# A change to a kernel

A Trainium2 kernel in Tile. Each change is traced through the code before it is run; then its result is given, and at the end why.

## The inputs

From the reference program:

~~~python
D_MODEL = 1024
BATCH = 1
SEQ = 512
DEPTH = 1
MIX_WIDTH = D_MODEL
CONV_WIDTH = MIX_WIDTH // 2
CONV_GROUPS = 8
CONV_K = 3
RET_WIDTH = MIX_WIDTH - CONV_WIDTH
RET_HEADS = 4
RET_HEAD_DIM = RET_WIDTH // RET_HEADS
RET_CHUNK = 128
ROPE_BASE = 10000.0
D_FF = 4 * D_MODEL
NORM_EPS = 1e-6
IN_COLS = 3 * CONV_WIDTH + 4 * RET_WIDTH
HEAD_DIM = 64
N_FOX_HEADS = 8
N_DSA_HEADS = 8
N_IDX_HEADS = 4
IDX_DIM = 64
TOPK_MAX = 256
Q_BLOCK = 128
N_BUCKETS = 32
MAX_DISTANCE = 128
D_FF_2 = 4 * D_MODEL
EPS = 1e-6
FOX_W = N_FOX_HEADS * HEAD_DIM
DSA_W = N_DSA_HEADS * HEAD_DIM
SPLIT_SIZES = [
    FOX_W, FOX_W, FOX_W,
    N_FOX_HEADS,
    DSA_W, DSA_W, DSA_W,
    N_IDX_HEADS * IDX_DIM,
    IDX_DIM,
    N_IDX_HEADS,
    D_MODEL, D_MODEL,
]
D_IN = int(sum(SPLIT_SIZES))
SPLIT_POINTS = [int(v) for v in np.cumsum(SPLIT_SIZES)[:-1]]
_drawn_inputs = setup_inputs
def setup_inputs(seed=0):
    out = dict(first_inputs(seed))
    for name, value in second_inputs(seed + 1).items():
        if name != "x":
            out[name + "_2"] = value
    return out
def setup_inputs(seed=0):
    import zlib
    import numpy as np
    out = dict(_drawn_inputs(seed))
    spreads = {}
    factors = {'ret_norm_g': 2.887,
     'g_norm1_2': 5.156,
     'b_forget_2': 7.234,
     'g_norm2_2': 3.928,
     'g_final_2': 2.906}
    for name, (base, spread) in spreads.items():
        noise = np.random.default_rng([zlib.crc32(name.encode()), seed]).standard_normal(out[name].shape)
        drawn = base * np.exp(spread * noise) if base else spread * noise
        out[name] = __import__('jax').numpy.asarray(drawn.astype(out[name].dtype))
    for name, factor in factors.items():
        out[name] = (out[name] * factor).astype(out[name].dtype)
    return out
~~~

## The kernel

This version passes the check below. Parts that the changes do not touch are left out, as marked.

~~~python
import numpy as np
import concourse.bass as bass
from concourse import mybir
F32 = mybir.dt.float32
F32R = mybir.dt.float32r
AF = mybir.ActivationFunctionType
OP = mybir.AluOpType
AX = mybir.AxisListType
S = 512
D = 1024
NT = S // 128
KT = D // 128
EPS = 1e-6
NEG = -1.0e30
LOWEST = -3.0e38
N_OUT = (1, S, D)
LAG = 3
WARM = 10
RATE = (0.55, 0.8)
VECS = [("norm1_g", 8), ("conv_w", 12), ("conv_norm_g", 4), ("norm2_g", 8), ("final_norm_g", 8),
        ("g_norm1_2", 8), ("g_norm2_2", 8), ("b_ada_2", 48)]
VOFF, _o = {}, 0
# ... lines 23 to 25 left out
NV = _o
def weight_groups():
    g = []
    def full(key, w, c0, n, r0=0):
        for j in range(n):
            g.append(((key, j), w, r0, 8, c0 + 256 * j, 256))
# ... lines 32 to 36 left out
        for key, c0 in (("cc", 512), ("ch", 1024), ("cb", 0)):
# ... lines 38 to 58 left out
    for up, down in (((0, 1), 0), ((2,), 1), ((3,), 2), ((), 3)):
        for c in up:
            full("m%d" % c, "w_mlp1_2", 1024 * c, 4)
        for hf in range(2):
            for kk in range(2):
                g.append((("o%d" % down, 2 * hf + kk), "w_mlp2_2", 1024 * down + 512 * kk, 4, 512 * hf, 512))
    return g
GROUPS = weight_groups()
GIDX = {k[0]: j for j, k in enumerate(GROUPS)}
def laid_out(inp):
# ... lines 69 to 75 left out
    out.update(k)
    w = np.empty((len(GROUPS), 128, 2048), np.float32)
    for j, (_, name, r0, nk, c0, nc_) in enumerate(GROUPS):
        w[j] = f[name][r0:r0 + 128 * nk, c0:c0 + nc_].reshape(nk, 128, nc_).transpose(1, 0, 2).reshape(128, 2048)
    out["wts"] = w
# ... lines 81 to 114 left out
def dap(ap, off, dims):
    return bass.AP(tensor=ap.tensor, offset=ap.offset + off, ap=dims)
class Kern:
    def __init__(self, nc, tc, I, out, dbg=None):
        self.nc, self.tc, self.I, self.out, self.dbg = nc, tc, I, out, dbg
        self.gdma, self.gsplit = {}, {}
        self.y, self.qkv, self.gates = {}, {}, {}
        self.pend = self.wait = None
        self.banks = []
    def S8(self, shape, dt=F32, name="s8t"):
        return self.s8.tile(shape, dt, tag="s8", name=name)
    def act(self, nk, dt, name):
        aps = []
        for t0 in range(0, nk, 4):
            t = self.S8([128, min(4, nk - t0), S], dt, name)
            aps += [t[:, j, :] for j in range(min(4, nk - t0))]
        return aps
    def W5(self, name, dt=F32, n=S):
        return self.wk.tile([128, n], dt, tag="w5", name=name)
    def X4(self, name, n=D):
        return self.wk.tile([128, n], F32, tag="x4", bufs=3, name=name)
    def P(self, tag, name):
        return self.ps.tile([128, S], F32, tag=tag, bufs={"M": 3, "A": 2, "B": 2, "C": 1}[tag], name=name)
    def small(self, n, name):
        return self.sm.tile([128, n], F32, tag="sm", name=name)
    def dump(self, name, aps):
        if self.dbg is None or name not in self.dbg:
            return
        for j, ap in enumerate(aps):
            self.nc.gpsimd.dma_start(self.dbg[name][j], ap if ap.dtype == F32 else ap.bitcast(F32))
    def col(self, name, j=0, n=1):
        o = VOFF[name] + j
        return self.V[:, o:o + n]
    def wdma(self, j):
        if j >= len(GROUPS) or j in self.gdma:
            return
        nk, ncol = GROUPS[j][3], GROUPS[j][5]
        if GROUPS[j][0] == ("qi", 0):
            raw = self.S8([128, nk, ncol], F32, "raw")
        else:
            raw = self.wp.tile([128, nk, ncol], F32, tag="raw", bufs=2, name="raw")
        self.nc.sync.dma_start(raw, self.I["wts"][j].rearrange("p (k c) -> p k c", k=nk))
        self.gdma[j] = raw
    def wsplit(self, j, part, parts=2, by_k=False):
        if j >= len(GROUPS):
            return
        nc = self.nc
        self.wdma(j)
        raw = self.gdma[j]
        nk, ncol = GROUPS[j][3], GROUPS[j][5]
        if j not in self.gsplit:
            if GROUPS[j][0] in (("rq", 0), ("qi", 0), ("m0", 0), ("m0", 1)):
                hi, lo = (self.S8([128, nk, ncol], F32R, "wqi") for _ in range(2))
            else:
                hi = self.wp.tile([128, nk, ncol], F32R, tag="whi", bufs=2, name="whi")
                lo = self.wp.tile([128, nk, ncol], F32R, tag="wlo", bufs=2, name="wlo")
            self.gsplit[j] = (hi, lo, set())
        hi, lo, done = self.gsplit[j]
        if (part, parts) in done:
            return
        done.add((part, parts))
        if by_k:
            ks = slice(part * nk // parts, (part + 1) * nk // parts)
            a, b, c = raw[:, ks, :], hi[:, ks, :], lo[:, ks, :]
        else:
            cs = slice(part * ncol // parts, (part + 1) * ncol // parts)
            a, b, c = raw[:, :, cs], hi[:, :, cs], lo[:, :, cs]
        if GROUPS[j][0][0] == "o3":
            g = self.gB[:, 0, GROUPS[j][4] + cs.start:GROUPS[j][4] + cs.stop]
            nc.vector.tensor_tensor(a, a, g.unsqueeze(1).to_broadcast([128, nk, cs.stop - cs.start]), op=OP.mult)
        nc.scalar.activation(b, a, AF.Copy)
        nc.vector.tensor_tensor(c, a, b.bitcast(F32), op=OP.subtract)
    def group(self, key):
        j = GIDX[key]
        for p in range(2):
            if j not in self.gsplit or len(self.gsplit[j][2]) < 2:
                self.wsplit(j, p)
        self.wdma(j + 1)
        return self.gsplit[j][0], self.gsplit[j][1]
    def mm3(self, ps, lh, ll, rh, rl, start, stop):
        mm = self.nc.tensor.matmul
        mm(ps, lh, rh, start=start, stop=False)
        mm(ps, lh, rl, start=False, stop=False)
        mm(ps, ll, rh, start=False, stop=stop)
    def tiles_T(self, cols, xh, xl, ts=slice(0, S), ks=None, part=(True, True), pss=None):
        nk = cols[0][0].shape[1]
        ks = list(range(nk)) if ks is None else ks
        n = ts.stop - ts.start
        if pss is None:
            pss = [self.P(self.banks.pop(0) if self.banks else "M" if j < 3 else "C", "mmps")[:, :n]
                   for j in range(len(cols))]
        for k in ks:
            for ps, (hi, lo, m) in zip(pss, cols):
                cs = slice(m * 128, (m + 1) * 128)
                self.mm3(ps, hi[:, k, cs], lo[:, k, cs], xh[k][:, ts], xl[k][:, ts],
                         part[0] and k == ks[0], part[1] and k == ks[-1])
        return pss
    def tile_N(self, ps, hi, lo, i, xh, xl, k0=0, nk=8, start=True, stop=True):
        mm = self.nc.tensor.matmul
        ts = slice(i * 128, (i + 1) * 128)
        for k in range(nk):
            mm(ps, xh[k0 + k][:, ts], hi[:, k, :], start=start and k == 0, stop=False)
            mm(ps, xl[k0 + k][:, ts], hi[:, k, :], start=False, stop=False)
            mm(ps, xh[k0 + k][:, ts], lo[:, k, :], start=False, stop=stop and k == nk - 1)
    def units_T(self, key, xh, xl, evac, m0=0):
        j = GIDX[key]
        nm = GROUPS[j][5] // 128
        def make(m):
            def mm():
                hi, lo = self.group(key)
                ps, = self.tiles_T([(hi, lo, m)], xh, xl)
                return lambda: evac(m0 + m, ps)
            return mm, [(j + 1, p) for p in range(2) if m == p * (nm // 2)], nm == 4
        return [make(m) for m in range(nm)]
    def units_N(self, key, xh, xl, evac):
        j = GIDX[key]
        def make(b):
            def mm():
                hi, lo = self.group(key)
                ps = self.P("M", "mmps")
                for t in range(2):
                    self.tile_N(ps[:, 256 * t:256 * t + 256], hi, lo, 2 * b + t, xh, xl)
                return lambda: evac(b, ps)
            return mm, [(j + 1, b)], False
        return [make(b) for b in range(2)]
    def later(self, f=None):
        if self.wait:
            self.wait()
        self.wait = f
    def flush(self):
        if self.pend:
            self.pend()
            self.pend = None
    def unit(self, u, front=None, fill=None, chain=None):
        if front:
            front()
        ev = u[0]()
        if chain:
            chain.chain_a()
        for j, p in u[1]:
            if p or chain:
                self.wsplit(j, p)
        if chain:
            chain.chain_b()
        self.flush()
        for j, p in u[1]:
            self.wsplit(j, p)
        if fill:
            fill()
        self.pend = ev
    def rstd(self, dst, ss, n, width, bias=EPS):
        ms = self.small(width, "ms")
        if isinstance(bias, float):
            self.nc.vector.tensor_scalar(ms, ss, 1.0 / n, bias, op0=OP.mult, op1=OP.add)
        else:
            self.nc.vector.scalar_tensor_tensor(ms, ss, 1.0 / n, bias, op0=OP.mult, op1=OP.add)
        self.nc.gpsimd.tensor_tensor(dst, ms, self.mhalf[:, :width], op=OP.pow)
    def colsum(self, ps1, sq, i):
        self.nc.tensor.matmul(ps1, sq[:, i * 128:(i + 1) * 128], self.ones[:, 0:1], start=True, stop=True)
    def hilo(self, hi, lo, src, scale=None):
        nc = self.nc
        if scale is None:
            nc.scalar.activation(hi, src, AF.Copy)
            nc.vector.tensor_tensor(lo, src, hi.bitcast(F32), op=OP.subtract)
        else:
            nc.scalar.mul(hi, src, scale)
            nc.vector.scalar_tensor_tensor(lo, src, scale, hi.bitcast(F32), op0=OP.mult, op1=OP.subtract)
    def bcast_cols(self, cols, tag, name):
        ps = self.P(tag, name)
        for i in range(cols.shape[1]):
            self.nc.tensor.transpose(ps[:, i * 128:(i + 1) * 128], cols[:, i:i + 1].to_broadcast([128, 128]),
                                     self.ident)
        return ps[:, :128 * cols.shape[1]]
    def norm_apply(self, items):
        nc = self.nc
        last = None
        for hi, lo, src, g, rB, shift in items:
            t = self.W5("na")[:, :src.shape[1]]
            nc.vector.scalar_tensor_tensor(t, src, g, rB, op0=OP.mult, op1=OP.mult)
            nc.scalar.activation(hi, t, AF.Identity, bias=shift)
            if last:
                last()
            last = lambda t=t, hi=hi, lo=lo, shift=shift: nc.vector.scalar_tensor_tensor(
                lo, t, shift, hi.bitcast(F32), op0=OP.add, op1=OP.subtract)
        last()
    def start(self):
        nc, I, cp = self.nc, self.I, self.cp
        self.ones = cp.tile([128, 128], F32, name="ones")
        nc.vector.memset(self.ones, 1.0)
        self.mhalf = cp.tile([128, 16], F32, name="mhalf")
        nc.vector.memset(self.mhalf, -0.5)
        warm = self.small(1, "warm")
        nc.scalar.activation(warm, self.ones[:, 0:1], AF.Tanh)
        if WARM:
            ps = self.P("A", "wu")
            for _ in range(WARM):
                nc.tensor.matmul(ps[:, :128], self.ones, self.ones, start=True, stop=True)
        C = cp.tile([128, NV + 258], F32, name="C")
        nc.gpsimd.dma_start(C, I["consts"])
        self.V, self.ident = C[:, :NV], C[:, NV:NV + 128]
        self.mask, self.ind = C[:, NV + 128:NV + 256], C[:, NV + 256:NV + 258]
        self.ht = [self.S8([128, 4, S], F32, "hT") for _ in range(2)]
        self.h = [self.ht[k // 4][:, k % 4, :] for k in range(KT)]
        raw, parts = [], []
        for g in range(2):
            raw.append(self.wp.tile([128, 8, 256], F32, tag="raw", bufs=2, name="raw"))
            parts.append(I["wts"][g].rearrange("p (k c) -> p k c", k=8))
            self.gdma[g] = raw[g]
        chunks = ((0, 1), (1, 2), (2, 4), (4, 6), (6, 8))
        for a, b in chunks:
            nc.sync.dma_start(raw[0][:, a:b, :], parts[0][:, a:b, :])
            nc.sync.dma_start(self.ht[a // 4][:, a % 4:a % 4 + b - a, :], I["x_t"][:, a:b, :])
            nc.sync.dma_start(raw[1][:, a:b, :], parts[1][:, a:b, :])
        self.rope = self.S8([128, 2, S], F32, "rope")
        nc.sync.dma_start(self.rope, I["k_rope"].rearrange("p (a s) -> p a s", a=2))
        ssq = self.W5("ssq1")
        uh, ul = self.act(KT, F32R, "uh"), self.act(KT, F32R, "ul")
        self.uh, self.ul = uh, ul
        pss = [self.P("MMMC"[j], "mmps") for j in range(4)]
        def square(k):
            if k == 0:
                nc.scalar.activation(ssq, self.h[k], AF.Square)
            else:
                sq = self.W5("sq1")
                nc.scalar.activation(sq, self.h[k], AF.Square)
                self.later(lambda: nc.vector.tensor_tensor(ssq, sq, ssq, op=OP.add))
        for a, b in chunks:
            for k in range(a, b):
                self.hilo(uh[k], ul[k], self.h[k], self.col("norm1_g", k))
                for g in range(2):
                    if k == a:
                        self.wsplit(g, a // (b - a), KT // (b - a), by_k=True)
                    hi, lo = self.gsplit[g][:2]
                    self.tiles_T([(hi, lo, 0), (hi, lo, 1)], uh, ul, ks=[k], part=(k == 0, k == 7),
                                 pss=pss[2 * g:2 * g + 2])
                    if (k, g) == (KT - 1, 0):
                        for q in range(KT - 1 - LAG, KT):
                            square(q)
                        self.later()
                        for p in range(2):
                            self.wsplit(2, p)
# ... lines 356 to 360 left out
    def stats1(self, ssq):
        nc, cp = self.nc, self.cp
        self.rs, self.rsh = cp.tile([128, 4], F32, name="rs1"), cp.tile([128, 4], F32, name="rsh1")
        ps = self.P("A", "st1")
        for i in range(NT):
            self.colsum(ps[:, i:i + 1], ssq, i)
        self.rstd(self.rs, ps[:, 0:4], D, 4)
        nc.vector.tensor_scalar(self.rsh, self.rs, 0.5, None, op0=OP.mult)
    def spread_rstd1(self):
        nc = self.nc
        pb = self.bcast_cols(self.rs, "A", "rB")
        self.rB, self.rBB = self.W5("rB"), self.W5("rBB")
        for a in range(2):
            nc.vector.tensor_tensor(self.rope[:, a, :], pb, self.rope[:, a, :], op=OP.mult)
        nc.scalar.copy(self.rB, pb)
        nc.vector.tensor_tensor(self.rBB, self.rB, self.rB, op=OP.mult)
# ... lines 377 to 386 left out
        def late_loads():
            nc.gpsimd.dma_start(self.dec, self.I["k_dec"].rearrange("p (h s) -> p h s", h=4))
            rg["b"] = self.W5("rgb")
            nc.gpsimd.dma_start(rg["b"], dap(self.I["ret_norm_g"], 0, [[0, 128], [1, S]]))
        def ev_rope(dst):
            def ev(m, ps):
                t1, t2 = self.W5("rp1"), self.W5("rp2")
                nc.scalar.copy(t2[0:64], ps[64:128])
                nc.scalar.copy(t2[64:128], ps[0:64])
                nc.vector.tensor_tensor(t1, ps, cosT, op=OP.mult)
                nc.vector.tensor_tensor(t2, t2, sinT, op=OP.mult)
                nc.vector.tensor_tensor(dst[m], t1, t2, op=OP.add)
            return ev
        def ev_v(g):
            def ev(b, ps):
                for t in range(2):
                    i = 2 * b + t
                    nc.scalar.mul(self.rv[:, i, g * 256:(g + 1) * 256], ps[:, 256 * t:256 * t + 256],
                                  self.rs[:, i:i + 1])
            return ev
        def ev_g(g):
            def ev(b, ps):
                cs = slice(g * 256, (g + 1) * 256)
                for t in range(2):
                    i = 2 * b + t
                    p = ps[:, 256 * t:256 * t + 256]
                    w = self.W5("th", n=256)
                    nc.scalar.activation(w, p, AF.Tanh, scale=self.rsh[:, i:i + 1])
                    nc.vector.scalar_tensor_tensor(w, w, 1.0, p, op0=OP.add, op1=OP.mult)
                    nc.vector.scalar_tensor_tensor(self.G[:, i, cs], w, self.rsh[:, i:i + 1], rg["b"][:, cs],
                                                   op0=OP.mult, op1=OP.mult)
            return ev
        def ev_cc(j, ps):
            t = self.W5("cp", n=S + 2)
            nc.vector.memset(t[:, 0:2], 0.0)
            nc.vector.tensor_tensor(t[:, 2:], ps, self.rBB, op=OP.mult)
            prod[j] = t
        def ev_ch(j, ps):
            t = prod.pop(j)
            nc.vector.tensor_tensor(t[:, 2:], ps, t[:, 2:], op=OP.mult)
            c = self.W5("cv")
            nc.vector.tensor_scalar(c, t[:, 0:S], self.col("conv_w", j), None, op0=OP.mult)
            nc.vector.scalar_tensor_tensor(c, t[:, 1:S + 1], self.col("conv_w", 4 + j), c, op0=OP.mult, op1=OP.add)
            nc.vector.scalar_tensor_tensor(c, t[:, 2:S + 2], self.col("conv_w", 8 + j), c, op0=OP.mult, op1=OP.add)
            nc.vector.tensor_tensor(c, c, self.rB, op=OP.mult)
            cv[j] = c
        csq = {}
        def ev_cb(j, ps):
            y = cv[j]
            nc.vector.tensor_tensor(y, ps, y, op=OP.mult)
            csq[j] = self.W5("csq")
            nc.scalar.activation(csq[j], y, AF.Square)
# ... lines 439 to 499 left out
        for key, ev in (("rv", ev_v), ("rg", ev_g)):
# ... lines 501 to 506 left out
        def plan(g, *slots):
            for n in slots:
                side.setdefault(n, []).append(lambda: next(g))
# ... lines 510 to 532 left out
    def ada_start(self):
        self.cB = self.X4("cB")
        self.nc.gpsimd.dma_start(self.cB, dap(self.I["c_2"], 0, [[0, 128], [1, D]]))
        self.adac = self.cp.tile([128, 48], F32, name="adacc")
        self.adaj = 0
        self.adaw = {}
    def ada_load(self, j):
        if j < 48:
            self.adaw[j] = self.X4("adaw")
            self.nc.gpsimd.dma_start(self.adaw[j], self.I["w_ada_t"][j])
# ... lines 543 to 555 left out
    def ada_end(self):
        nc = self.nc
        self.ada = self.cp.tile([128, 48], F32, name="ada")
        nc.vector.tensor_tensor(self.ada, self.adac, self.col("b_ada_2", 0, 48), op=OP.add)
        self.cg1 = self.cp.tile([128, 8], F32, name="cg1")
# ... lines 561 to 563 left out
        self.cg2 = self.cp.tile([128, 8], F32, name="cg2")
        nc.vector.scalar_tensor_tensor(self.cg2, self.ada[:, 32:40], 1.0, self.col("g_norm2_2", 0, 8),
                                       op0=OP.add, op1=OP.mult)
        self.gh = self.cp.tile([128, 8], F32, name="gh")
# ... lines 568 to 573 left out
        def ev(m, ps):
            h = self.h[m]
            nc.vector.tensor_tensor(h, ps, h, op=OP.add)
            self.hilo(self.u2h[m], self.u2l[m], h, self.col("norm2_g", m))
            if m == 0:
                nc.scalar.activation(self.ssq, h, AF.Square)
            else:
                sq = self.W5("sq")
                nc.scalar.activation(sq, h, AF.Square)
                nc.vector.tensor_tensor(self.ssq, sq, self.ssq, op=OP.add)
# ... lines 584 to 611 left out
    def l1_rstd2(self):
        nc = self.nc
        self.r2B = self.W5("r2B")
        ps = self.P("A", "r2ps")
        nc.tensor.matmul(ps, self.ones, self.ssq, start=True, stop=True)
        t = self.W5("r2t")
        nc.vector.tensor_scalar(t, ps, 1.0 / D, EPS, op0=OP.mult, op1=OP.add)
        nc.vector.reciprocal(self.r2B, t)
    def up_evac(self, hh, hl, by=None):
        nc = self.nc
        def ev(m, ps, ts=slice(0, S)):
            r = self.W5("relu")[:, :ts.stop - ts.start]
            if by is None:
                nc.scalar.activation(r, ps, AF.Relu)
                nc.vector.tensor_tensor(r, r, r, op=OP.mult)
            else:
                nc.vector.scalar_tensor_tensor(r, ps, 0.0, by, op0=OP.max, op1=OP.mult)
                nc.vector.scalar_tensor_tensor(r, ps, 0.0, r, op0=OP.max, op1=OP.mult)
            nc.scalar.activation(hh[m][:, ts], r, AF.Copy)
            nc.vector.tensor_tensor(hl[m][:, ts], r, hh[m].bitcast(F32)[:, ts], op=OP.subtract)
        return ev
    def mlp_up(self, key, c, uh, ul, store, skip=0, by=None):
        if c not in store:
            store[c] = (self.act(8, F32R, "hdh"), self.act(8, F32R, "hdl"))
        ev = self.up_evac(*store[c], by=by)
        return [u for g in range(skip, 4) for u in self.units_T((key % c, g), uh, ul, ev, 2 * g)]
    def l1_down(self, c, store, acc):
        nc = self.nc
        hh, hl = store[c]
        def ev(m, ps, ts=slice(0, S)):
            h = self.h[m]
            if c == 0:
                nc.scalar.copy(acc[m], ps)
            elif c == 1:
                nc.vector.tensor_tensor(acc[m], ps, acc[m], op=OP.add)
            elif c == 2:
                nc.vector.tensor_tensor(acc[m], ps, acc[m], op=OP.add)
                nc.vector.tensor_tensor(acc[m], acc[m], self.r2B, op=OP.mult)
                nc.vector.tensor_tensor(h, acc[m], h, op=OP.add)
            else:
                nc.vector.tensor_tensor(h, ps, h, op=OP.add)
                self.squares(m, h)
# ... lines 654 to 657 left out
    def squares(self, m, h):
        nc = self.nc
        t = self.X4("sqn").rearrange("p (w c) -> p w c", w=2) if m else None
        d = t if m else self.sqs
        nc.scalar.activation(d[:, 0], h, AF.Square)
        nc.scalar.activation(d[:, 1], h, AF.Square, scale=self.col("final_norm_g", m))
        if m:
            self.later(lambda: nc.vector.tensor_tensor(self.sqs, t, self.sqs, op=OP.add))
# ... lines 666 to 698 left out
    def boundary(self):
# ... lines 700 to 703 left out
        TS = [slice(0, 256), slice(256, 512)]
        fg = self.col("final_norm_g", 0, 8)
        pss, r1, rf, pb = {}, {}, {}, {}
        def mm(m, th):
            hi, lo = self.gsplit[GIDX["dn3", m // 2]][:2]
            if th == 0:
                pss[m] = self.P("M" if m < 7 else "C", "mmps")
            self.tiles_T([(hi, lo, m % 2)], hh, hl, TS[th], pss=[pss[m][:, TS[th]]])
        def ev(m, th):
            ts = TS[th]
            sq = self.W5("sqh").rearrange("p (w c) -> p w c", w=2)
            h = self.h[m][:, ts]
            nc.vector.tensor_tensor(h, pss[m][:, ts], h, op=OP.add)
            nc.scalar.activation(sq[:, 0], h, AF.Square)
            nc.scalar.activation(sq[:, 1], h, AF.Square, scale=fg[:, m:m + 1])
            self.later(lambda: nc.vector.tensor_tensor(self.sqs[:, :, ts], sq, self.sqs[:, :, ts], op=OP.add))
        def stats(th):
            ps = self.P("A", "bst")
            for w in range(2):
                for i in range(2):
                    self.colsum(ps[:, 2 * w + i:2 * w + i + 1], self.sqs[:, w], 2 * th + i)
            em = self.small(2, "em")
            rf[th] = self.cp.tile([128, 2], F32, name="rf%d" % th)
            r1[th] = self.small(2, "r1")
            nc.vector.tensor_scalar(em, ps[:, 0:2], EPS / D, EPS * EPS, op0=OP.mult, op1=OP.add)
            self.rstd(r1[th], ps[:, 2:4], D, 2, bias=em)
            self.rstd(rf[th], ps[:, 0:2], D, 2)
        def spread(th):
            pb[th] = self.bcast_cols(r1[th], "B", "r1B")
        def apply(th, ks):
            ts = TS[th]
            self.norm_apply([(uh[k][:, ts], ul[k][:, ts], self.h[k][:, ts], self.cg1[:, k:k + 1], pb[th],
                              self.ada[:, k:k + 1]) for k in ks])
        def split(key):
            for p in range(2):
                self.wsplit(GIDX[key], p)
# ... lines 740 to 768 left out
        self.qi, self.kk = qi[:, 0:2], qi[:, 2]
        self.sf = self.W5("sf")
        def first_evac(th, pss):
            nc.scalar.copy(self.sf[:, TS[th]], pss[0])
            for m in range(2):
                nc.scalar.copy(self.qi[:, m, TS[th]], pss[1 + m])
# ... lines 775 to 784 left out
        def rest():
            first_evac(1, p1)
            nc.vector.tensor_copy(self.kk[0:64], self.sf[0:64])
            nc.vector.tensor_copy(self.kk[64:128], self.sf[0:64])
# ... lines 789 to 805 left out
    def l2_small_load(self):
        nc = self.nc
        t = self.S8([128, 2, 8, 128], F32R, "shi")
        self.shi, self.slo = t[:, 0], t[:, 1]
        r = self.X4("sraw").rearrange("p (k c) -> p k c", k=8)
        nc.gpsimd.dma_start(r, self.I["wsmall"])
        nc.scalar.activation(self.shi, r, AF.Copy)
        nc.vector.tensor_tensor(self.slo, r, self.shi.bitcast(F32), op=OP.subtract)
    def l2_forget(self):
# ... lines 815 to 817 left out
        R = slice(96, 104)
# ... lines 819 to 835 left out
        self.wi = self.l2.tile([128, NT, 4], F32, tag="wi", name="wi")
# ... lines 837 to 841 left out
        self.Ft = self.l2.tile([128, NT, 8], F32, tag="Ft", name="Ft")
        nc.vector.tensor_copy(self.Ft, pF.rearrange("p (i c) -> p i c", i=NT)[:, :, 96:104])
        yield
    def bias_load(self):
        nc, I = self.nc, self.I
        self.rb = self.l2.tile([32, 8], F32, tag="rb", name="rb")
        nc.gpsimd.dma_start(self.rb, I["rel_bias_2"])
        self.oh = self.X4("oh", n=640)
        nc.gpsimd.dma_start(self.oh[0:32], I["k_onehot"])
        self.bf = self.l2.tile([128, 1], F32, tag="bf", name="bf")
        nc.gpsimd.dma_start(self.bf[96:104], dap(I["b_forget_2"], 0, [[1, 8], [1, 1]]))
    def bias_table(self):
        nc = self.nc
        t = self.X4("rbt", n=640)
        for c0, n in ((0, 512), (512, 128)):
            p = self.P("A", "rbp")
            nc.tensor.matmul(p[0:8, :n], self.rb, self.oh[0:32, c0:c0 + n], start=True, stop=True)
            nc.vector.tensor_copy(t[0:8, c0:c0 + n], p[0:8, :n])
        nc.gpsimd.dma_start(self.bd, t[0:8])
    def l2_select(self):
        nc = self.nc
        self.sel = self.S8([128, 3, S], F32, "sel")
        for i in (3, 2, 1):
            W = 128 * (i + 1)
            isc = self.W5("isc")
            for hd in range(4):
                R = slice(64 * (hd % 2), 64 * (hd % 2) + 64)
# ... lines 869 to 882 left out
            for r in range(16):
                m8 = self.sm.tile([128, 8], F32, tag="m8", bufs=2, name="m8")
# ... lines 885 to 898 left out
        def evq(m, ps):
            nc.scalar.mul(q[m], ps, 0.125)
        def evk(m, ps):
            nc.scalar.copy(k[m], ps)
        def evv(g):
            return lambda b, ps: nc.scalar.copy(v[:, 2 * b:2 * b + 2, g * 256:(g + 1) * 256],
                                                ps.rearrange("p (t c) -> p t c", t=2))
# ... lines 906 to 912 left out
    def gate_units(self, kind):
        g = self.gates[kind] = self.act(KT, F32, "g" + kind)
        ev = lambda m, ps: self.nc.scalar.activation(g[m], ps, AF.Tanh, scale=0.5)
        return [u for j in range(4) for u in self.units_T(("g" + kind, j), self.uh, self.ul, ev, 2 * j)]
    def yacts(self, kind):
        self.y[kind] = (self.act(4, F32R, "y%sh" % kind), self.act(4, F32R, "y%sl" % kind))
# ... lines 919 to 924 left out
        def ev_bf(m, ps):
            g = self.gates["f"][m]
            nc.vector.scalar_tensor_tensor(g, g, 1.0, ps, op0=OP.add, op1=OP.mult)
# ... lines 928 to 931 left out
        at = Attention(self)
# ... lines 933 to 942 left out
            def front(n=n, tick=tick):
                if n in (1, 4):
                    step(fg, 1)
                if tick:
                    at.front()
# ... lines 948 to 970 left out
        def ev(m, ps):
            t = self.W5("br")
            nc.vector.scalar_tensor_tensor(t, self.gates["d"][m], 1.0, ps, op0=OP.add, op1=OP.mult)
            nc.vector.tensor_tensor(t, t, self.gates["f"][m], op=OP.add)
            self.hilo(self.mh[m], self.ml[m], t)
# ... lines 976 to 982 left out
    def l2_wout(self):
        nc = self.nc
        self.sqc = self.W5("sqc")
        TS = [slice(0, 256), slice(256, 512)]
        pss, r, pb = {}, {}, {}
        def ev(m, ps):
            x = self.x2[m]
            nc.vector.scalar_tensor_tensor(x, ps, self.gh[:, m:m + 1], x, op0=OP.mult, op1=OP.add)
            if m == 0:
                nc.scalar.activation(self.sqc, x, AF.Square)
            else:
                s = self.W5("sq2")
                nc.scalar.activation(s, x, AF.Square)
                self.later(lambda: nc.vector.tensor_tensor(self.sqc, s, self.sqc, op=OP.add))
        def evh(m, th):
            ts = TS[th]
            x = self.x2[m][:, ts]
            q = self.W5("sqh")[:, :256]
            nc.vector.scalar_tensor_tensor(x, pss[m][:, ts], self.gh[:, m:m + 1], x, op0=OP.mult, op1=OP.add)
            nc.scalar.activation(q, x, AF.Square)
            self.later(lambda: nc.vector.tensor_tensor(self.sqc[:, ts], q, self.sqc[:, ts], op=OP.add))
        def mm(m, th):
            hi, lo = self.gsplit[GIDX["wo2", m // 2]][:2]
            if th == 0:
                pss[m] = self.P("M" if m < 7 else "C", "mmps")
            self.tiles_T([(hi, lo, m % 2)], self.mh, self.ml, TS[th], pss=[pss[m][:, TS[th]]])
        def stats(th):
            ps = self.P("A", "nst")
            for i in range(2):
                self.colsum(ps[:, i:i + 1], self.sqc, 2 * th + i)
            r[th] = self.small(2, "r22")
            self.rstd(r[th], ps[:, 0:2], D, 2)
        def spread(th):
            pb[th] = self.bcast_cols(r[th], "B", "r2Bp")
        def apply(th, ks):
            ts = TS[th]
            self.norm_apply([(uh[k][:, ts], ul[k][:, ts], self.x2[k][:, ts], self.cg2[:, k:k + 1], pb[th],
                              self.ada[:, 24 + k:25 + k]) for k in ks])
        def split(key):
            for p in range(2):
                self.wsplit(GIDX[key], p)
        g = self.group(("wo2", 0))
        cols = [(g[0], g[1], 0), (g[0], g[1], 1)]
        p0 = self.tiles_T(cols, self.mh, self.ml, ks=[0, 1, 2, 3], part=(True, False))
        self.flush()
        split(("wo2", 1))
        self.tiles_T(cols, self.mh, self.ml, ks=[4, 5, 6, 7], part=(False, True), pss=p0)
        self.pend = lambda: [ev(m, p0[m]) for m in range(2)]
        for u in self.units_T(("wo2", 1), self.mh, self.ml, ev, 2):
# ... lines 1032 to 1035 left out
        for m in (4, 5):
            mm(m, 0)
        self.flush()
        split(("wo2", 3))
        split(("m0", 0))
        self.wdma(GIDX["m0", 1])
        evh(4, 0)
        evh(5, 0)
        for m in (6, 7):
            mm(m, 0)
            evh(m, 0)
        self.later()
        split(("m0", 1))
        mm(4, 1)
        stats(0)
        evh(4, 1)
        mm(5, 1)
        spread(0)
        evh(5, 1)
        apply(0, range(0, 4))
        mm(6, 1)
        evh(6, 1)
        self.wdma(GIDX["m0", 2])
        apply(0, range(4, 5))
        mm(7, 1)
        evh(7, 1)
        self.later()
        apply(0, range(5, 7))
        store = {0: (self.act(8, F32R, "hdh"), self.act(8, F32R, "hdl"))}
        upv = self.up_evac(*store[0])
        q0 = self.gsplit[GIDX["m0", 0]]
        c0 = [(q0[0], q0[1], m) for m in range(2)]
        pa = self.tiles_T(c0, uh, ul, TS[0], ks=[0, 1, 2, 3], part=(True, False))
        stats(1)
        apply(0, range(7, 8))
        q1 = self.gsplit[GIDX["m0", 1]]
        c1 = [(q1[0], q1[1], m) for m in range(2)]
        self.tiles_T(c0, uh, ul, TS[0], ks=[4, 5, 6, 7], part=(False, True), pss=pa)
        spread(1)
        apply(1, range(KT))
# ... lines 1076 to 1089 left out
    def x2_natural(self):
        nc = self.nc
        self.x2n = [self.S8([128, 2, D], F32, "x2n") for _ in range(2)]
        for i in range(NT):
            for hf in range(2):
                ps = self.P("AB"[hf], "x2T")
                for j in range(4):
                    nc.tensor.transpose(ps[:, j * 128:(j + 1) * 128], self.x2[4 * hf + j][:, i * 128:(i + 1) * 128],
                                        self.ident)
                nc.scalar.copy(self.x2n[i // 2][:, i % 2, hf * 512:(hf + 1) * 512], ps)
            yield
        self.gB = self.S8([128, 2, D], F32, "gB")
        nc.gpsimd.dma_start(self.gB[:, 1, :], dap(self.I["g_final_2"], 0, [[0, 128], [1, D]]))
        for hf in range(2):
            nc.scalar.copy(self.gB[:, 0, hf * 512:(hf + 1) * 512],
                           self.bcast_cols(self.ada[:, 40 + 4 * hf:44 + 4 * hf], "AB"[hf], "g2p"))
        yield
    def l2_down(self, c, store):
        nc = self.nc
        hh, hl = store[c]
        last = c == 3
        if last:
            self.ssf, self.base = self.l2.tile([128, 12], F32, name="ssf"), self.l2.tile([128, 4], F32, name="base")
        units = []
        for hf in range(2):
            cs = slice(hf * 512, (hf + 1) * 512)
            pss = {}
            def make(kk, i, hf=hf, cs=cs, pss=pss):
                key = ("o%d" % c, 2 * hf + kk)
                halves = last and hf == 1 and i == NT - 1
                def residual(ps, cs, acc):
                    n = cs.stop - cs.start
                    t = self.W5("dt")[:, :n]
                    x = self.x2n[i // 2][:, i % 2, cs]
                    if last:
                        nc.vector.tensor_tensor(x, ps, x, op=OP.add)
                    else:
                        nc.vector.tensor_tensor(t, ps, self.gB[:, 0, cs], op=OP.mult)
                        nc.vector.tensor_tensor(x, t, x, op=OP.add)
                    if last:
                        nc.scalar.activation(t, x, AF.Square, accum_out=self.ssf[:, acc:acc + 1])
                def ev():
                    if kk == 0 or halves:
                        return
                    residual(pss[i], cs, 3 * i + hf)
                    if last and hf:
                        self.later()
                    if last:
                        self.scaled(i, hf)
                def mm():
                    hi, lo = self.group(key)
                    if kk == 0:
                        pss[i] = [self.P(t, "dn")[:, :256] for t in "MC"] if halves else self.P("AB"[i // 2], "dn")
                    if not halves:
                        self.tile_N(pss[i], hi, lo, i, hh, hl, 4 * kk, 4, start=(kk == 0), stop=(kk == 1))
                        return ev
                    for b in range(2):
                        bs = slice(256 * b, 256 * b + 256)
                        self.tile_N(pss[i][b], hi[:, :, bs], lo[:, :, bs], i, hh, hl, 4 * kk, 4, start=(kk == 0),
                                    stop=(kk == 1))
                        if kk == 1:
                            if b == 0:
                                self.flush()
                            if b:
                                self.later()
                            residual(pss[i][b], slice(cs.start + 256 * b, cs.start + 256 * b + 256), 3 * i + 1 + b)
                            self.scaled(i, 1 + b)
                    return ev
                return mm, [(GIDX[key] + 1, i // 2)] if i % 2 == 0 else [], True
            units += [make(kk, i) for kk in range(2) for i in range(NT)]
        return units
    def scaled(self, i, part):
        nc = self.nc
        x = self.x2n[i // 2][:, i % 2, :]
        g = self.gB[:, 1, :]
        ss = self.ssf[:, 3 * i:3 * i + 3]
        base = self.base[:, i:i + 1]
        final = i == NT - 1
        if part == 0:
            nc.vector.tensor_scalar(base, ss[:, 0:1], 1.0 / D, EPS, op0=OP.mult, op1=OP.add)
            nc.vector.tensor_tensor(x[:, :512], x[:, :512], g[:, :512], op=OP.mult)
            return
        if final and part == 1:
            nc.vector.scalar_tensor_tensor(base, ss[:, 1:2], 1.0 / D, base, op0=OP.mult, op1=OP.add)
            nc.vector.tensor_tensor(x[:, 512:768], x[:, 512:768], g[:, 512:768], op=OP.mult)
            return
        ms, r = self.small(1, "ms"), self.small(1, "fr")
        nc.vector.scalar_tensor_tensor(ms, ss[:, part:part + 1], 1.0 / D, base, op0=OP.mult, op1=OP.add)
        nc.gpsimd.tensor_tensor(r, ms, self.mhalf[:, 0:1], op=OP.pow)
        of = self.out.rearrange("b s d -> (b s) d")[i * 128:(i + 1) * 128, :]
        if final:
            nc.vector.tensor_tensor(x[:, 768:], x[:, 768:], g[:, 768:], op=OP.mult)
            nc.vector.tensor_scalar(x[:, 512:], x[:, 512:], r, None, op0=OP.mult)
            nc.sync.dma_start(of[:, 512:], x[:, 512:])
            nc.scalar.mul(x[:, :512], x[:, :512], r)
            nc.scalar.dma_start(of[:, :512], x[:, :512])
            return
        (nc.vector if i == NT - 2 else nc.gpsimd).tensor_tensor(x[:, 512:], x[:, 512:], g[:, 512:], op=OP.mult)
        def end():
            nc.vector.tensor_scalar(x[:, 512:], x[:, 512:], r, None, op0=OP.mult)
            nc.scalar.mul(x[:, :512], x[:, :512], r)
            nc.sync.dma_start(of, x)
        self.later(end)
    def l2_mlp(self, store):
        up = lambda c, **k: self.mlp_up("m%d", c, self.uh, self.ul, store, **k)
        dn = lambda c: self.l2_down(c, store)
        xn = self.x2_natural()
        for n, f in enumerate((lambda: up(0, skip=2), lambda: up(1), lambda: dn(0), lambda: up(2), lambda: dn(1),
                               lambda: up(3), lambda: dn(2), lambda: dn(3))):
            for j, u in enumerate(f()):
                if n == 0 and j < 4:
                    next(xn)
                if n == 1 and j == 0:
                    next(xn)
                self.unit(u)
        self.flush()
    def build(self, upto=99):
        tc = self.tc
        from contextlib import ExitStack
        with ExitStack() as st:
            P = lambda name, bufs, **kw: st.enter_context(tc.tile_pool(name=name, bufs=bufs, **kw))
            self.cp = P("const", 1)
            self.s8 = P("s8", 16)
            self.wp = P("wts", 1)
            self.wk = P("work", 8)
            self.sm = P("small", 8)
            self.l2 = P("l2", 1)
            dr = P("dram", 1, space=bass.MemoryType.DRAM)
            self.x1d = [dr.tile([128, S], F32, name="x1d%d" % k) for k in range(KT)]
            self.fd = dr.tile([8, S], F32, name="fd")
            self.bd = dr.tile([8, 640], F32, name="bd")
# ... lines 1221 to 1237 left out
class Attention:
    def __init__(self, K):
        self.K, self.nc = K, K.nc
        self.ticks = [(kind, a, ii) for kind in "fd" for a in range(4) for ii in ((3,), (2,), (1, 0))]
        self.n = 0
        self.lg, self.bh, self.PT, self.qk = {}, {}, {}, {}
        self.pv_at, self.yev = {}, None
    def done(self):
        return self.n > len(self.ticks) + 1
    def bias(self, t):
        if t >= len(self.ticks) or t % 3:
            return
        kind, a, _ = self.ticks[t]
        for h in (2 * a, 2 * a + 1):
            bh = self.bh[kind, h] = self.K.W5("bh")
            if kind == "f":
                self.nc.sync.dma_start(bh, dap(self.K.fd, h * S, [[0, 128], [1, S]]))
            else:
                self.nc.sync.dma_start(bh, dap(self.K.bd, h * 640, [[1, 128], [1, S]]))
    def parts(self, t):
        _, a, ii = self.ticks[t]
        r = []
        for par in range(2):
            o = 0
            for i in ii:
                r.append((2 * a + par, i, S * par + o, o, 128 * (i + 1)))
                o += 128 * (i + 1)
        return r
    def prep(self, t):
        if t >= len(self.ticks):
            return
        nc, K = self.nc, self.K
        kind = self.ticks[t][0]
        lg = self.lg[t] = K.X4("lg")
        for h, i, o, _, W in self.parts(t):
            d, bh = lg[:, o:o + W], self.bh[kind, h]
            if kind == "f":
                nc.scalar.activation(d, bh[:, :W], AF.Identity, bias=K.Ft[:, i, h:h + 1])
                nc.gpsimd.tensor_tensor(d[:, W - 128:], d[:, W - 128:], K.mask, op=OP.add)
            else:
                m = K.mask if i == 0 else K.sel[:, i - 1, :W]
                nc.vector.tensor_tensor(d, bh[:, W - 1::-1], m, op=OP.add)
    def front(self):
# ... lines 1281 to 1283 left out
        if n < len(self.ticks):
# ... lines 1285 to 1288 left out
            for i in ii:
                W = 128 * (i + 1)
                for par in range(2):
                    R = slice(64 * par, 64 * par + 64)
                    nc.tensor.matmul(self.qk[n][par][:, o:o + W], q[a][R, i * 128:(i + 1) * 128], k[a][R, :W],
                                     start=True, stop=True)
                o += W
        if n - 2 in self.pv_at:
            kind, a = self.pv_at.pop(n - 2)
            v = K.qkv[kind][2]
            po = K.P("C", "po")
            for j in range(NT):
                for par in range(2):
                    h = 2 * a + par
                    nc.tensor.matmul(po[64 * par:64 * par + 64, j * 128:], v[:, j, h * 64:(h + 1) * 64],
                                     self.PT[kind, h][:, j, j * 128:], start=(j == 0), stop=(j == NT - 1),
                                     skip_group_check=True)
            yh, yl = K.y[kind]
            self.yev = lambda a=a: K.hilo(yh[a], yl[a], po)
        self.tev = []
        if 0 <= n - 1 < len(self.ticks):
            kind, a, ii = self.ticks[n - 1]
            lg = self.lg.pop(n - 1)
# ... lines 1312 to 1324 left out
    def chain_a(self):
        nc, K, n = self.nc, self.K, self.n
        self.now = []
        if n < len(self.ticks):
            lg, qk = self.lg[n], self.qk.pop(n)
            for h, i, o, b, W in self.parts(n):
                st = K.sm.tile([128, 4], F32, tag="st", bufs=8, name="st")
# ... lines 1332 to 1350 left out
_INS = ["x", "norm1_g", "w_in", "conv_w", "conv_norm_g", "ret_norm_g", "w_out", "norm2_g", "w_up", "w_down",
        "final_norm_g", "c_2", "w_ada_2", "b_ada_2", "g_norm1_2", "w_in_2", "b_forget_2", "rel_bias_2",
        "w_branch_fox_2", "w_branch_dsa_2", "w_out_2", "g_norm2_2", "w_mlp1_2", "w_mlp2_2", "g_final_2"]
def kernel(**inputs):
# ... lines 1355 to 1359 left out
    I = {n: nc.dram_tensor(n, a.shape, mybir.dt.from_np(a.dtype), kind="ExternalInput").ap()
         for n, a in arrays.items()}
    out = nc.dram_tensor("out_0", N_OUT, F32, kind="ExternalOutput").ap()
# ... lines 1363 to 1367 left out
~~~

## The check

Each version is built for the chip and then run in the instruction-level simulator with its race detector on. The run must end, and the outputs must be finite and agree with the reference within bounds. A version can fail by a data race, a semaphore race, a deadlock, NaN or inf, wrong values, a read of memory that it has not written, or a refusal by the build. The simulator fills memory that was never written with NaN and refuses most reads of bytes that still belong to an earlier tile. Tile gives a tile its slot at its first write; tiles of one tag take their slots in the order in which the code first writes them, while other ready work may be reordered; a deadlock over slots is found when the kernel is built.

## Change 1, to the kernel above

~~~diff
--- before.py
+++ after.py
@@ -177,11 +177,12 @@
             ks = slice(part * nk // parts, (part + 1) * nk // parts)
             a, b, c = raw[:, ks, :], hi[:, ks, :], lo[:, ks, :]
         else:
-            cs = slice(part * ncol // parts, (part + 1) * ncol // parts)
+            cs = slice(part * ncol // parts, (part + 1) * ncol // parts) if part >= 0 else slice(0, ncol)
             a, b, c = raw[:, :, cs], hi[:, :, cs], lo[:, :, cs]
-        if GROUPS[j][0][0] == "o3":
+        if part < 0:
             g = self.gB[:, 0, GROUPS[j][4] + cs.start:GROUPS[j][4] + cs.stop]
             nc.vector.tensor_tensor(a, a, g.unsqueeze(1).to_broadcast([128, nk, cs.stop - cs.start]), op=OP.mult)
+            return
         nc.scalar.activation(b, a, AF.Copy)
         nc.vector.tensor_tensor(c, a, b.bitcast(F32), op=OP.subtract)
     def group(self, key):
@@ -238,9 +239,9 @@
             return mm, [(j + 1, b)], False
         return [make(b) for b in range(2)]
     def later(self, f=None):
-        if self.wait:
-            self.wait()
-        self.wait = f
+        w, self.wait = self.wait, f
+        if w:
+            w()
     def flush(self):
         if self.pend:
             self.pend()
@@ -1131,9 +1132,9 @@
                 def ev():
                     if kk == 0 or halves:
                         return
+                    self.later()
                     residual(pss[i], cs, 3 * i + hf)
-                    if last and hf:
-                        self.later()
+                    self.later()
                     if last:
                         self.scaled(i, hf)
                 def mm():
@@ -1150,46 +1151,50 @@
                         if kk == 1:
                             if b == 0:
                                 self.flush()
-                            if b:
-                                self.later()
                             residual(pss[i][b], slice(cs.start + 256 * b, cs.start + 256 * b + 256), 3 * i + 1 + b)
-                            self.scaled(i, 1 + b)
+                            self.later()
+                    if kk == 1:
+                        self.scaled(i, 1)
                     return ev
-                return mm, [(GIDX[key] + 1, i // 2)] if i % 2 == 0 else [], True
+                nxt = GIDX[key] + 1
+                if nxt < len(GROUPS) and GROUPS[nxt][0][0] == "o3":
+                    return mm, [(nxt, i - 1)] if i < 3 else [], True
+                return mm, [(nxt, i // 2)] if i % 2 == 0 else [], True
             units += [make(kk, i) for kk in range(2) for i in range(NT)]
         return units
-    def scaled(self, i, part):
+    def scaled(self, i, hf):
         nc = self.nc
         x = self.x2n[i // 2][:, i % 2, :]
         g = self.gB[:, 1, :]
         ss = self.ssf[:, 3 * i:3 * i + 3]
         base = self.base[:, i:i + 1]
         final = i == NT - 1
-        if part == 0:
+        cs = slice(512 * hf, 512 * hf + 512)
+        (nc.gpsimd if hf and i < NT - 2 else nc.vector).tensor_tensor(x[:, cs], x[:, cs], g[:, cs], op=OP.mult)
+        if hf == 0:
             nc.vector.tensor_scalar(base, ss[:, 0:1], 1.0 / D, EPS, op0=OP.mult, op1=OP.add)
-            nc.vector.tensor_tensor(x[:, :512], x[:, :512], g[:, :512], op=OP.mult)
-            return
-        if final and part == 1:
-            nc.vector.scalar_tensor_tensor(base, ss[:, 1:2], 1.0 / D, base, op0=OP.mult, op1=OP.add)
-            nc.vector.tensor_tensor(x[:, 512:768], x[:, 512:768], g[:, 512:768], op=OP.mult)
             return
         ms, r = self.small(1, "ms"), self.small(1, "fr")
-        nc.vector.scalar_tensor_tensor(ms, ss[:, part:part + 1], 1.0 / D, base, op0=OP.mult, op1=OP.add)
-        nc.gpsimd.tensor_tensor(r, ms, self.mhalf[:, 0:1], op=OP.pow)
         of = self.out.rearrange("b s d -> (b s) d")[i * 128:(i + 1) * 128, :]
-        if final:
-            nc.vector.tensor_tensor(x[:, 768:], x[:, 768:], g[:, 768:], op=OP.mult)
-            nc.vector.tensor_scalar(x[:, 512:], x[:, 512:], r, None, op0=OP.mult)
-            nc.sync.dma_start(of[:, 512:], x[:, 512:])
-            nc.scalar.mul(x[:, :512], x[:, :512], r)
-            nc.scalar.dma_start(of[:, :512], x[:, :512])
-            return
-        (nc.vector if i == NT - 2 else nc.gpsimd).tensor_tensor(x[:, 512:], x[:, 512:], g[:, 512:], op=OP.mult)
+        def rstd():
+            if final:
+                nc.vector.scalar_tensor_tensor(base, ss[:, 1:2], 1.0 / D, base, op0=OP.mult, op1=OP.add)
+            k = 2 if final else 1
+            nc.vector.scalar_tensor_tensor(ms, ss[:, k:k + 1], 1.0 / D, base, op0=OP.mult, op1=OP.add)
+            nc.gpsimd.tensor_tensor(r, ms, self.mhalf[:, 0:1], op=OP.pow)
+            self.wait = end
         def end():
             nc.vector.tensor_scalar(x[:, 512:], x[:, 512:], r, None, op0=OP.mult)
             nc.scalar.mul(x[:, :512], x[:, :512], r)
-            nc.sync.dma_start(of, x)
-        self.later(end)
+            if final:
+                nc.sync.dma_start(of[:, 512:], x[:, 512:])
+                nc.scalar.dma_start(of[:, :512], x[:, :512])
+            else:
+                nc.sync.dma_start(of, x)
+        self.wait = rstd
+        if final:
+            self.later()
+            self.later()
     def l2_mlp(self, store):
         up = lambda c, **k: self.mlp_up("m%d", c, self.uh, self.ul, store, **k)
         dn = lambda c: self.l2_down(c, store)
~~~

### Trace

1. Hunks in order.
 - `wsplit`: `part < 0` now selects the whole column range, multiplies raw by `gB` in place and returns; the `"o3"` test is gone. Touches tags raw, whi, wlo and the `done` set.
 - `later`: the pending callback is swapped out before it runs.
 - `ev` in `l2_down`: `self.later()` before and after `residual`, for all down passes.
 - The `halves` path: one `later()` per half, one `scaled(i, 1)` after both.
 - The unit side list: successors in "o3" get parts -1, 0, 1 at i = 0, 1, 2.
 - `scaled`: split into the immediate multiply, `rstd` and `end`; touches x2n, base, ssf, tag sm, and the output DMAs.

2. Is every o3 group scaled exactly once, before its split? The group loop ends with `((3,), 2), ((), 3)`, so o2's four groups are followed directly by o3's four. The predecessor of ("o3",0) is ("o2",3), and ("o3",n) follows ("o3",n-1). With key ("o2",3), `GROUPS[nxt][0][0]` is "o3", and the units i = 0, 1, 2 carry (nxt,-1), (nxt,0), (nxt,1); i = 3 carries nothing.
 - In `unit` at i = 0, `if p or chain` sees p = -1, which is truthy, so `wsplit(nxt, -1)` runs before the flush. After the flush the second loop calls it again, and `if (part, parts) in done: return` stops a second multiply, because (-1, 2) is recorded.
 - At i = 1, p = 0 is falsy, so it runs after the flush. At i = 2, p = 1 runs before the flush.
 - The order is therefore scale, left half, right half. The same holds for o3,0 to o3,1, then 2, then 3. Single scaling is closed by the `done` set.

3. Could `group` misread the set, which now holds up to three entries? `len(...) < 2` would be fooled if {-1, 0} were present with part 1 missing. `group(key)` for an o3 key is first called at the next key's i = 0 unit, after i = 2 of the previous key, so the set is {-1, 0, 1}. For ("o3",0) this crosses from dn(2) to dn(3); `f()` is called in the loop after the units of the earlier entry ran. No part is missing.

4. Is the multiply correct in shape and bytes? An "o" entry is (key, name, r0, 4, 512*hf, 512). With `part < 0`, cs is slice(0, 512), so g is `gB[:, 0, 512*hf : 512*hf+512]`, broadcast to [128, 4, 512]. raw is [128, 4, 512]. For hf = 1 the range is 512 to 1024 of D = 1024. `gB` plane 0 is written by `nc.scalar.copy` in `x2_natural`. Its fifth step is run by `n == 1 and j == 0`, long before dn(2). All operands are SBUF fp32 on VectorE, starting at partition 0, so the start quadrants of the inputs agree.
 The following activation and subtract read raw after the in-place write, an ordinary tracked dependency.

5. Do slots suffer from hi/lo being requested at part -1 but written later? The slot is bound at first write, which is part 0 at i = 1. whi has 2 buffers: the current key holds one, and the other belonged to the key before, whose matmuls were all issued earlier. raw for nxt was loaded by `self.wdma(j + 1)` inside `group(key)`; its slot came from key-1, whose split was already issued. VectorE's multiply waits only for that DMA and for gB. No wait points at a later instruction, so there is no cycle.

6. When nxt is past the end (key ("o3",3)), the short circuit `nxt < len(GROUPS)` gives the old list, and `wsplit` returns at `if j >= len(GROUPS)`. Non-o3 successors keep parts 0 and 1.

7. `later`: does any other callback depend on the old order? The printed callbacks only issue an instruction and do not touch `self.wait`, so swapping first gives the same sequence. In `later()`, `self.wait` becomes None, then `w()` may set it, and the value survives, which `rstd` needs.
 In dn(0) to dn(2) the two new calls run a leftover callback or nothing; whether one remains after `l2_wout` is decided in lines left out, but either way it would be issued earlier than before, not dropped.

8. Run dn(3), hf = 0. For each i: `residual` adds ps into x on VectorE, ScalarE squares x with accumulation into ssf column 3i, then `scaled(i, 0)` multiplies x[:, :512] by g and sets base from `ss[:, 0:1]`, which that activation wrote. The multiply after the square is a tracked write after read. Nothing is left pending: the hf = 0 branch returns before `self.wait = rstd`.

9. hf = 1, i = 0: `later()` is empty, the residual goes to ssf column 1, the GpSimd multiply runs on x[:, 512:], and wait = rstd0. i = 1: the first `later()` runs rstd0, which sets wait = end0; the residual follows; the second `later()` runs end0; then scaled sets wait = rstd1. No callback is overwritten, because the slot is empty when `self.wait = rstd` runs.
 i = 2's ev is pending when i = 3's mm runs. At b = 0 `self.flush()` executes it: rstd1, residual 2, end1, wait = rstd2. Then half 0's residual goes to acc 10, and `later()` runs rstd2 (wait = end2). At b = 1 the residual goes to acc 11, and `later()` runs end2. Then `scaled(3, 1)` sets wait = rstd3, and the two trailing `later()` calls run rstd3 and end3. All four rows are stored.

10. Are the sums right? For i < 3, k = 1 reads ssf column 3i+1, written as acc `3*i + hf`. For i = 3, base gains `ss[:, 1:2]` (column 10) and ms uses k = 2 (column 11); base began from column 9 in hf = 0, since `halves` is false there. Column 3i+2 for i < 3 is unwritten and unread. EPS enters once. Each half of x is multiplied by g once: part 0 covers 0:512, hf = 1 covers 512:1024, including both quarters of i = 3 after both squares have read them.

11. Late binding: ms, r, x, of, base and ss are locals of each `scaled` call, so the delayed closures keep their own row. `end` is defined before any `rstd` runs. ms and r are requested in `scaled` and first written in `rstd`, in program order, two per row, against 8 slots.

12. Engine legality: GpSimd handles x, g, ms, mhalf and r, all SBUF; the PSUM operands stay in `residual` on VectorE, one PSUM input each. The Trainium skill states that GpSimd cannot access PSUM, and no new operand breaks that. The GpSimd multiply, VectorE scaling in `end` and the store touch the same x bytes in traced order, and Tile generates those waits. Final stores come from SP and ACT on disjoint columns after both scalings.

13. PSUM lifetimes: pss tiles of tags A and B are last read in `residual`, which stays within the same ev. For hf = 1, kk = 0, i = 0 the tag A tile reuses the slot of hf = 0, i = 0, whose ev was flushed already. The M and C halves are separate tiles, so b = 1's matmuls and b = 0's evacuation are in separate banks.

14. Weighing: no fault was met. The riskiest new access is the whole-group in-place scale at part -1, which would go wrong if repeated or late; `if (part, parts) in done: return` and the -1, 0, 1 list order close it. The second risk, a lost callback, is closed by the hand run in step 9. The forecast is that the version passes.

Verdict before the run: it passes the check (chance of passing: 93 in 100).

### Result

The version passed the check.

## Why change 1 passed

A near version produced NaN or inf:

~~~text
output 0 (1, 512, 1024): relative error nan (under 2e-2 is asked for); farthest at (0, 0, 0): nan for -1.6719441413879395; 131072 of 524288 elements are not finite
~~~

From that version to this one:

~~~diff
--- before.py
+++ after.py
@@ -1133,7 +1133,8 @@
                     if kk == 0 or halves:
                         return
+                    self.later()
                     residual(pss[i], cs, 3 * i + hf)
+                    self.later()
                     if last:
-                        self.later()
                         self.scaled(i, hf)
                 def mm():
@@ -1149,5 +1150,4 @@
                                     stop=(kk == 1))
                         if kk == 1:
-                            self.later()
                             if b == 0:
                                 self.flush()
~~~

Each `scaled(i, 1)` ends with `self.wait = rstd`, a plain assignment that discards whatever callback is still waiting. `rstd` itself does `self.wait = end`, so two `later()` calls must run between one row tile's `scaled` and the next.

The first `self.later()` in `ev`, before `residual`, supplies one; the `self.later()` after `residual` supplies the other. At i = 1 they issue `rstd0` and `end0`, and the slot is empty when `rstd1` is assigned.

The near version had only the second call. At i = 1 that call ran `rstd0`, which left `end0` waiting, and `scaled` then replaced it with `rstd1`. The scaling and store of row tile 0 were never issued. One tile is 128 × 1024 = 131072 elements, exactly the count of non-finite elements in the message, and (0, 0, 0) lies in that tile. The output there was never written, and the simulator fills such memory with NaN.

Tile 1 survived in the near version because its `later()` ahead of `self.flush()` at i = 3 ran `rstd1`, and the one inside the flushed `ev` ran `end1`. Tiles 2 and 3 also drained. The rule comes from the code: one slot, two deferred stages.

On a chip. No chip run of this version is shown, and a pass in the simulator leaves that open.

The trace in hindsight. The forecast was right. Step 9 decided it: its hand run of `rstd0`, `end0`, `rstd1` and the drain at i = 3 agrees with the code, and the near version's 131072 elements confirm that the first `later()` carries the weight. Step 14 ranked the in-place scaling at part -1 above the lost callback; the near run shows the callback to be a break that really occurs, while a failure of the scaling is not run. Step 7 left open whether `l2_wout` leaves a callback pending, because lines are left out; the pass shows that this does no visible harm. The pass also agrees with the single scaling of each o3 group in steps 2 and 3.

To carry over. When deferred work is split into two stages that share one pending slot, count the drain calls between successive assignments to the slot for every loop trip. Each stage needs its own drain before the next plain assignment, or a store vanishes without an error at build.
